# A change to a kernel

A Trainium2 kernel in raw Bass. Each change is traced through the code before it is run; then its result is given, and at the end why.

## The inputs

From the reference program:

~~~python
D_MODEL = 1024
BATCH = 1
SEQ = 256
DEPTH = 1
GRID_W = 64
CTX_LEN = 256
NH_M = 4
DQK_M = D_MODEL // 8
DV_M = D_MODEL // 4
MLSTM_CHUNK = 128
NH_D = 8
DH_D = D_MODEL // 16
Q_BLOCK = 128
ROPE_BASE = 10000.0
N_EXPERTS = 32
TOP_K = 4
D_FF = D_MODEL
SWIGLU_LIMIT = 7.0
SWIGLU_ALPHA = 1.702
EXPERT_BLOCK = 128
NORM_EPS = 1e-6
SPLIT_SIZES = (NH_M * DQK_M, NH_M * DQK_M, NH_M * DV_M, 4 * NH_M, NH_M * DV_M,
               NH_D * 2 * DH_D, NH_D * 2 * DH_D, NH_D * 2 * DH_D, D_MODEL, D_MODEL)
IN_COLS = sum(SPLIT_SIZES)
DEPTH_2 = 2
N_META = 16
BLOCK = 128
PAD = BLOCK - N_META
D_RNN = D_MODEL
LRU_BLOCKS = 8
LRU_BS = D_RNN // LRU_BLOCKS
LRU_C = 8.0
CONV_A = 4
N_Q_HEADS = 16
N_KV_HEADS = 2
HEAD_DIM = 64
Q_PER_KV = N_Q_HEADS // N_KV_HEADS
WINDOW = 128
Q_DIM = N_Q_HEADS * HEAD_DIM
KV_DIM = N_KV_HEADS * HEAD_DIM
EVEN_IN = 2 * D_RNN + Q_DIM + 2 * KV_DIM
EVEN_MIX = D_RNN + Q_DIM
D_SSM = 2 * D_MODEL
SSD_HEADDIM = 64
SSD_HEADS = D_SSM // SSD_HEADDIM
def setup_inputs(seed=0):
    out = dict(first_inputs(seed))
    for name, value in second_inputs(seed + 1).items():
        if name != "x":
            out[name + "_2"] = value
    return out
def setup_inputs(seed=0):
    import zlib
    import numpy as np
    out = dict(_drawn_inputs(seed))
    spreads = {}
    factors = {'mlstm_norm_g': 15.088,
     'diff_norm_g': 9.536,
     'router_b': 3.156,
     'exp_b1': 8.0,
     'exp_b2': 37.553,
     'l0_lru_b_a_2': 40.372,
     'l0_lru_b_x_2': 8.0,
     'l0_ffn_conv_b_2': 5.439,
     'l1_ssm_conv_b_2': 7.747,
     'l1_ffn_conv_b_2': 8.0,
     'norm2_g': 2.673}
    for name, (base, spread) in spreads.items():
        noise = np.random.default_rng([zlib.crc32(name.encode()), seed]).standard_normal(out[name].shape)
        drawn = base * np.exp(spread * noise) if base else spread * noise
        out[name] = jnp.asarray(drawn.astype(out[name].dtype))
    for name, factor in factors.items():
        out[name] = (out[name] * factor).astype(out[name].dtype)
    return out
~~~

## The kernel

This version passes the check below. Parts that the changes do not touch are left out, as marked.

~~~python
import math
from contextlib import ExitStack
import concourse.bass as bass
from concourse import mybir
import numpy as np
F32 = mybir.dt.float32
I32 = mybir.dt.int32
U32 = mybir.dt.uint32
ALU = mybir.AluOpType
ACT = mybir.ActivationFunctionType
AX_X = mybir.AxisListType.X
P = 128
D = 1024
KT = D // P
# ... lines 15 to 17 left out
NH_M, DV_M = 4, 256
NH_D, DH_D = 8, 64
LAM_INIT = 0.8 - 0.6 * math.exp(-0.3 * 0)
GRID_W, ROPE_BASE = 64, 10000.0
NE, TOPK, FF = 32, 4, 1024
LIMIT, ALPHA = 7.0, 1.702
GROUP = 32
# ... lines 25 to 77 left out
META = 16
L = META + T
# ... lines 80 to 82 left out
FT = FF2 // P
# ... lines 84 to 91 left out
R = 6
UW = 2048
NL = 2
def layout(items):
    at, out = 0, {}
# ... lines 97 to 116 left out
        at, n = CONST[name]
# ... lines 118 to 176 left out
        at, n = PARAM[name]
        out[:, at:at + n] = np.asarray(value).reshape(-1, n)
    both = np.stack([i["c"][0], i["c_ctx"]])
# ... lines 180 to 227 left out
def lay_out(i):
# ... lines 229 to 256 left out
    for n in (0, 1):
        out[f"w_up{n}"] = units(interleave(i[f"l{n}_ffn_w_up_2"]))
        out[f"w_down{n}"] = deep_units(i[f"l{n}_ffn_w_down_2"], 2)
    return {name: np.ascontiguousarray(a) for name, a in out.items()}
ARENA = 31744
LATE, LAST = META - 2, META
# ... lines 263 to 269 stand in the diff
    def __init__(self, eng, sem):
        self.eng, self.sem, self.n = eng, sem, 0
# ... lines 272 to 277 left out
        self.eng, self.sem, self.i, self.per, self.n = eng, sem, i, per, 0
# ... lines 279 to 286 left out
        self.unit = self.tile = self.out = self.norm = 0
def program(nc, dram, out):
    with ExitStack() as ctx:
# ... lines 290 to 292 left out
        def sem(name):
            if name not in sems:
                sems[name] = ctx.enter_context(nc.semaphore(name))
            return sems[name]
# ... lines 297 to 303 left out
        bank = ctx.enter_context(nc.psum_tensor("bank", [P, 8, 512], F32))
# ... lines 305 to 320 left out
        def prm(name, a=0, n=1):
            at = PARAM[name][0] + a
            return par[:, at:at + n]
# ... lines 324 to 337 left out
        tail, first_unit = [], {}
# ... lines 339 to 366 left out
        for n, unit in enumerate(order):
# ... lines 368 to 386 left out
        def tile_out(eng, at, last_in_unit):
            if last_in_unit:
                at.unit += 1
                eng.wait_ge(sem("unit_used"), at.unit)
            else:
                at.tile += 1
                eng.wait_ge(sem("tile_done"), at.tile)
            b = at.out % NL
            at.out += 1
            return bank[:, 6 + b, :], sem(f"bank_read{b}")
        def tile_skip(at, last_in_unit):
            if last_in_unit:
                at.unit += 1
            else:
                at.tile += 1
            at.out += 1
        def tile_taken(eng, at, last_in_unit):
            b, n = at.out % NL, at.out // NL + 1
            tile_skip(at, last_in_unit)
            eng.wait_ge(sem(f"bank_read{b}"), n)
        def project(pe, at, n_units, rhs, n, first=None, behind=None, a=0):
# ... lines 408 to 420 left out
        def quarters(s):
            v = ring[:, s, :].rearrange("p (q j c m) -> p c j q m", q=KT // 2, j=2, c=2)
            return v[:, 0, 0], v[:, 0, 1], v[:, 1, 0], v[:, 1, 1]
# ... lines 424 to 426 left out
        def project_seven(pe, at, n_units, a):
            h = (L - a) // 2
            b11, b21, b22 = halves(ub, 0, 0, a), halves(ub, 1, 0, a), halves(ub, 1, 1, a)
            for unit in range(n_units):
                s = slot_filled(pe, at)
                n, at.seven = at.seven, at.seven + 1
                a11, a12, a21, a22 = quarters(s)
                low, mid, high = SEVEN_BANKS[n % 2]
                if n >= 2:
                    pe.wait_ge(sem("seven_read"), n - 1)
# ... lines 437 to 441 left out
                product(low, 0, a11, b11)
# ... lines 443 to 455 stand in the diff
            for unit in range(n_units):
# ... lines 457 to 466 left out
        def project_deep(pe, at, parts, kt, rhs, n, outs=KT, first=None, done=None, a=0):
# ... lines 468 to 483 left out
        def norm_squares(act, src, dst, tiles=KT):
            for k in range(tiles):
                act.activation(dst(k), src(k), ACT.Square).then_inc(sem("squares"), 1)
        def norm_sums(pe, at, sq, n, tiles=KT):
# ... lines 488 to 492 left out
        def norm_root(act, at, dst, n, width, a=0):
# ... lines 494 to 541 left out
        cact = sb("cact", [P, 2 * KT, 16])
# ... lines 543 to 589 left out
        Place.at = 30720
# ... lines 591 to 606 left out
        most_f = take(1)
# ... lines 608 to 611 left out
        order_i = sb("order_i", [P, NE], I32)
        topi = sb("topi", [P, TT, 8], U32)
        most_i = sb("most_i", [P, 1], I32)
        Place.at = 0
# ... lines 616 to 634 left out
        Place.at = second
        up = take(2, 2, L + 2)
        cv = take(2, 2, L)
        gl = take(2, L)
        actF = take(FT, L)
        wsum = take(SUMS, 4, UW // 4)
        usum = take(4, KT // 2, L // 2, at=27136)
        Place.at = second
# ... lines 643 to 667 left out
        lru1 = sb("lru1", [P, KT])
        lru2 = sb("lru2", [P, KT])
        lru3 = sb("lru3", [P, KT])
        nlru = sb("nlru", [P, KT])
# ... lines 672 to 680 left out
        def _(sp):
            def fill(n, src, width):
                if n >= R:
                    sp.wait_ge(sem("unit_used"), n - R + 1)
                sp.dma_start(ring[:, n % R, 0:width], src).then_inc(sem(f"filled{n % R}"), 16)
            sp.dma_start(par[:, :], dram["params"]).then_inc(sem("par_loaded"), 16)
            sp.dma_start(xT, dram["xT"]).then_inc(sem("x_loaded"), 16)
            sp.dma_start(ctxT[:, :, :], dram["ctxT"]).then_inc(sem("x_loaded"), 16)
            sp.dma_start(con[:, 0:FIRST], dram["consts"][:, 0:FIRST]).then_inc(sem("ones_loaded"), 16)
            for n, (src, width) in enumerate(stream):
                fill(n, src, width)
            known = {0: 0}
            for n, (at, j) in enumerate(order):
# ... lines 694 to 700 stand in the diff
                elif s < len(spare):
                    sp.wait_ge(sem("phase"), 4 * 4)
                elif s == ES - 1:
                    sp.wait_ge(sem("merged"), 1)
                else:
                    sp.wait_ge(sem("unit_used"), MOE0 - (MOE0 - 1 - (s - len(spare))) % R)
# ... lines 707 to 713 stand in the diff
                sp.nop().then_inc(sem("more_used"), R)
                with sp.Fori(0, MORE) as b:
                    with sp.Fori(0, NE) as r:
                        e = sp.value_load(order_i[0:1, bass.ds(r, 1)], min_val=0, max_val=NE - 1)
                        for j in range(EU):
                            sp.wait_ge(sem("more_used"), (b * NE + r) * EU + (j + 1))
                            name, c = ("w_e1", j) if j < KT else ("w_e2", j - KT)
                            sp.dma_start(ring[:, j % R, :], dram[name][bass.ds(e, 1), c, :, :].rearrange("a p n -> (a p) n"))\
                              .then_inc(sem(f"expert_filled{j % R}"), 16)
                sp.wait_ge(sem("more_used"), R + MORE * NE * EU)
            with sp.Else():
                sp.nop()
            for j in range(R):
                name, count = last_use[len(spare) + (TAIL0 + j) % R]
                sp.wait_ge(sem(name), count)
                fill(TAIL0 + j, *tail[j])
            for n, (src, width) in enumerate(tail):
                if n >= R:
                    fill(TAIL0 + n, src, width)
            for k in range(0, KT, 2):
                sp.wait_ge(sem("h_ready"), 4 * KT + k + 2)
                sp.dma_start(out[:, k:k + 2, :], xT[:, k:k + 2, :]).then_inc(sem("stored"), 16)
            sp.wait_ge(sem("stored"), 16 * KT // 2)
        @block.scalar
        def _(act):
# ... lines 739 to 745 stand in the diff
                act.activation(sq.rearrange("p a (b c) -> p (a b) c", c=512)[:, k, T:2 * T], ctxT[:, k, :],
                               ACT.Square).then_inc(sem("squares"), 1)
# ... lines 748 to 750 left out
            act.activation(ada[:, 0, :], bank[:, 6, :], ACT.Copy).then_inc(sem("ada_copied"), 1)
            at.unit = KT
            for j in range(2):
                for k in range(KT):
                    act.wait_ge(sem("u_scaled"), KT * j + k + 1)
                    act.activation(u[:, k, j * T:(j + 1) * T], u[:, k, j * T:(j + 1) * T], ACT.Identity,
                                   bias=mod[:, k, j:j + 1]).then_inc(sem("u_ready"), 1)
            def copy_tiles(n_units, dst, width, func=ACT.Copy):
                for n in range(2 * n_units):
                    o, free = tile_out(act, at, n % 2 == 1)
                    act.activation(dst(n), o[:, 0:width], func).then_inc(free, 1)
            def copy_tokens(n_units, dst):
                for n in range(n_units):
                    for t in range(4):
                        o, free = tile_out(act, at, t == 3)
                        act.activation(dst[:, t, n * 256:(n + 1) * 256], o[:, 0:256], ACT.Copy).then_inc(free, 1)
# ... lines 767 to 770 left out
            act.activation(gt1[:, :, :], gt1[:, :, :], ACT.Exp, scale=-1.0).then_inc(sem("gate_step"), 1)
# ... lines 772 to 790 left out
            def gate_copy(n):
                free = tile_out(act, at, n % 2 == 1)[1]
# ... lines 793 to 805 left out
                       .then_inc(sem("ada_copied"), 1)
# ... lines 807 to 809 left out
            act.activation(ada[:, 1, :], bank[:, 6, :], ACT.Copy).then_inc(sem("ada_copied"), 1)
# ... lines 811 to 814 left out
            act.activation(rs8[:, 0:4, :], bank[:, 0:2, :].rearrange("p a (b c) -> p (a b) c", c=T), ACT.Sqrt,
                           bias=cst("eps"), scale=1.0 / DV_M).then_inc(sem("head_root"), 1)
# ... lines 817 to 825 left out
            for h in range(NH_D):
                if h >= 2:
                    act.wait_ge(sem("a_turned"), 2 * (h - 1))
                for j in range(4):
                    act.wait_ge(sem("negmax"), 4 * h + j + 1)
                    act.activation(PA[:, h % 2, j, :], bank[:, j, :], ACT.Exp, bias=nm[:, h % 2, j:j + 1],
                                   scale=DH_D ** -0.5, accum_out=den[:, h % 2, j:j + 1]).then_inc(sem("probs"), 1)
# ... lines 833 to 845 left out
            act.activation(rs8[:, :, :], bank[:, 0:4, :].rearrange("p a (b c) -> p (a b) c", c=T), ACT.Sqrt,
                           bias=cst("eps"), scale=1.0 / (2 * DH_D)).then_inc(sem("head_root"), 1)
# ... lines 848 to 850 left out
            act.wait_ge(sem("bank_read0"), at.out // NL)
# ... lines 852 to 879 left out
            for i, (ka, kb) in enumerate(LEAD_PARTS):
                act.wait_ge(sem("gathered"), i + 1)
                for k in range(ka, kb):
                    ins = act.activation(xe[:, 0, k, 0:LEAD], bank[:, i, (k - ka) * LEAD:(k - ka + 1) * LEAD], ACT.Identity,
                                         bias=mod[:, 24 + k, 0:1])
# ... lines 885 to 915 left out
            def sigmoid(g):
# ... lines 917 to 919 left out
                act.activation(sgm[:, g % 2, :], hg[:, g % 2, :], ACT.Sigmoid, scale=ALPHA).then_inc(sem("sig_ready"), 1)
# ... lines 921 to 928 left out
            for n in range(NI + 2):
                before = ITEMS[n - 1][1] if 1 <= n <= NI else []
                quad, chunk = quad_due(n), chunk_due(n)
                if n == 1:
                    act.wait_ge(sem("bias_step"), 1)
# ... lines 934 to 940 stand in the diff
                if before:
# ... lines 942 to 957 left out
            with act.If(most > 0):
                more_barrier(act, 1)
                with act.Fori(0, MORE) as b:
                    with act.Fori(0, NE) as r:
# ... lines 962 to 970 left out
                        act.wait_ge(sem("more_used"), i * EU + (R + KT))
                        for g in range(2):
                            act.activation(ht[:, g, :], bank[:, 4 + g, :], ACT.Copy).then_inc(sem("ht_ready"), 1)
                        for g in range(2):
                            act.wait_ge(sem("h_biased"), i * 2 + (GROUPS + g + 1))
                            act.activation(sgm[:, g, :], hg[:, g, :], ACT.Sigmoid, scale=ALPHA).then_inc(sem("sig_ready"), 1)
                        act.wait_ge(sem("more_used"), i * EU + (R + EU))
# ... lines 978 to 988 left out
            def first_tiles():
                for k in range(KT):
                    act.wait_ge(sem("x2_ready"), k + 1)
                    act.activation(ym[:, k, META:], xT[:, k, :], ACT.Copy, scale=fin_g[:, k:k + 1]).then_inc(sem("ug_ready"), 1)
                    act.activation(sqb[:, k, META:], xT[:, k, :], ACT.Square, scale=fin_w[:, k:k + 1]).then_inc(sem("squares"), 1)
# ... lines 994 to 1001 left out
                act.activation(rs2, bank[:, 4, 0:T], ACT.Sqrt, bias=cst("eps"), scale=1.0 / D).then_inc(sem("norm_root"), 1)
            def pre_tiles(g, a=0):
                for k in range(KT):
                    act.wait_ge(sem("h_ready"), at.h + k + 1)
                    act.activation(ym[:, k, a:], hT[:, k, a:], ACT.Copy, scale=prm(g, k)).then_inc(sem("ug_ready"), 1)
# ... lines 1007 to 1009 left out
            def result_tiles(parts, g, a=0):
                sqrt_table()
                for k in range(KT):
                    for _ in range(parts - 1):
                        at.unit += 1
                    o, free = tile_out(act, at, True)
                    act.activation(sqb[:, k, a:], o[:, a:L], ACT.Square).then_inc(sem("squares"), 1)
                    act.activation(ym[:, k, a:], o[:, a:L], ACT.Copy, scale=prm(g, k)).then_inc(free, 1)
                norm_root(act, at, rsb[:, a:], L, D, a)
            at.seven = 0
            def seven_first(b, a):
                h = (L - a) // 2
                low = SEVEN_BANKS[at.seven % 2][0]
                at.seven += 1
                at.unit += 1
                act.wait_ge(sem("unit_used"), at.unit)
                act.activation(up[:, b, 0, 2 + a:].rearrange("p (l t) -> p l t", l=2),
# ... lines 1027 to 1042 stand in the diff
                ffn_gelu(FT - 1, a2)
                at.ffn += FT
            def ffn_gelu(j, a):
                act.wait_ge(sem("ffn_conv"), at.ffn + j + 1)
                act.activation(gl[:, j % 2, a:], cv[:, j % 2, 0, a:], ACT.Gelu_apprx_tanh).then_inc(sem("ffn_gelu"), 1)
            at.ffn = 0
# ... lines 1049 to 1055 stand in the diff
                act.activation(rg[:, n, :], bank[:, b, 0:L], ACT.Sigmoid, bias=prm("lru_ba", n))
                act.activation(ig[:, n, :], bank[:, b + 1, 0:L], ACT.Sigmoid, bias=prm("lru_bx", n))\
                   .then_inc(sem("lru_gate_read"), 1)
            for n in range(8):
                if n < 2:
                    tile_skip(at, n % 2 == 1)
                else:
                    o, free = tile_out(act, at, n % 2 == 1)
                    act.activation(xr[:, n, 3:], o[:, 0:L], ACT.Copy).then_inc(free, 1)
                if n >= 3:
                    lru_sigmoids(n - 3)
            def gate_tile(n):
                o, free = tile_out(act, at, n % 2 == 1)
                act.activation(ga[:, n, :], o[:, 0:L], ACT.Copy).then_inc(free, 1)
            for n in range(3):
# ... lines 1071 to 1077 stand in the diff
            act.wait_ge(sem("lru_tanh"), 8)
            for n in range(8):
                act.activation(rg[:, n, :], rg[:, n, :], ACT.Exp, scale=nlru[:, n:n + 1]).then_inc(sem("lru_decay"), 1)
            for n in range(4, 8):
                gate_tile(n)
            act.wait_ge(sem("bank_read0"), at.out // 2)
# ... lines 1084 to 1086 left out
            o, free = tile_out(act, at, False)
            act.activation(k0[:, :], o[:, 0:L], ACT.Copy).then_inc(free, 1)
            act.wait_ge(sem("lru_ratio"), 8)
            act.activation(th[:, :, :], th[:, :, :], ACT.Sqrt, scale=2.0).then_inc(sem("lru_root"), 1)
            o, free = tile_out(act, at, True)
            act.activation(v0[:, 0:2, :], o[:, 0:2 * P].rearrange("p (a b) -> p a b", a=2), ACT.Copy)
            act.activation(v0[0:META, 2, :], o[0:META, 2 * P:3 * P], ACT.Copy).then_inc(free, 1)
            def swa_exp(i):
                act.wait_ge(sem("swa_negmax"), i + 1)
                b = i % 4
                for t, (a, z) in enumerate(swa_spans(i)):
                    act.activation(sc[:, b, a:z], sc[:, b, a:z], ACT.Exp, bias=snm[:, b, t:t + 1],
                                   scale=HD ** -0.5, accum_out=sden[:, b, t:t + 1])
                n = len(swa_spans(i))
                act.activation(ssk[:, b, 0:n], snm[:, b, 0:n], ACT.Exp, bias=prm("sinks", i)).then_inc(sem("swa_exp"), 1)
# ... lines 1102 to 1118 left out
            for j in range(10):
# ... lines 1120 to 1122 left out
                if j < 8:
                    o, free = tile_out(act, at, j % 2 == 1)
# ... lines 1125 to 1144 left out
            for n in range(2, ST):
                o, free = tile_out(act, at, n % 2 == 1)
# ... lines 1147 to 1160 left out
            for n in range(CT):
                o, free = tile_out(act, at, n % 2 == 1)
# ... lines 1163 to 1194 left out
        def _(dve):
# ... lines 1196 to 1199 left out
            def modulation(g, b):
# ... lines 1201 to 1203 left out
                bias = prm("ada_b", 16 * g, 16).rearrange("p (q c) -> p q c", q=4)
# ... lines 1205 to 1269 left out
            def divide(i):
# ... lines 1271 to 1274 left out
                for j in range(2):
                    dst = aout[:, 2 * h + j, :] if d == 0 else tmp[:, j, :]
# ... lines 1277 to 1345 left out
            for p in range(4):
                for branch in range(2):
                    for c in range(2):
                        n = 2 * p + c
                        dve.wait_ge(sem("gate_sig"), 2 * n + branch + 1)
                        o, free = tile_out(dve, at, c == 1)
# ... lines 1352 to 1354 left out
                        else:
                            dve.tensor_tensor(tmg, o[:, 0:T], gb[:, n, :], ALU.mult).then_inc(free, 1)
                            dve.wait_ge(free, (at.out + 1) // NL)
# ... lines 1358 to 1361 left out
            for k in range(8):
                o, free = tile_out(dve, at, k % 2 == 1)
                dve.scalar_tensor_tensor(out=xT[:, k, :], in0=o[:, 0:T], scalar=mod[:, 16 + k, 0:1], in1=xT[:, k, :],
                                         op0=ALU.mult, op1=ALU.add).then_inc(free, 1)
# ... lines 1366 to 1399 left out
            chain(dve.tensor_tensor(rank[0:2 * NE, :], rank[0:2 * NE, :], cst("half")[0:2 * NE, :], ALU.add))
# ... lines 1401 to 1407 stand in the diff
                chain(dve.tensor_tensor(pg[:, t, 0:NE], pg[:, t, 0:NE], chosen[:, t, 0:NE], ALU.mult))
                chain(dve.reduce_sum(gsum[:, t:t + 1], pg[:, t, 0:NE], AX_X))
                chain(dve.reciprocal(gsum[:, t:t + 1], gsum[:, t:t + 1]))
                dve.tensor_scalar(pg[:, t, 0:NE], pg[:, t, 0:NE], gsum[:, t:t + 1], None, ALU.mult)\
# ... lines 1412 to 1418 stand in the diff
            def select(c):
# ... lines 1420 to 1448 left out
            def bias(part, e):
                return b1P[:, part * KT:(part + 1) * KT, e:e + 1].rearrange("p (q c) o -> p c q o", c=2)\
                          .to_broadcast([P, 2, 4, GROUP])
            def activate(g, n, i):
# ... lines 1453 to 1455 left out
                biased = step(dve.tensor_tensor(four(gate), four(bank[:, 6, 0:256]), bias(0, e), ALU.add))
                linear = step(dve.tensor_tensor(four(lin), four(bank[:, 6, 256:512]), bias(1, e), ALU.add))
# ... lines 1458 to 1463 left out
                gated = step(dve.scalar_tensor_tensor(out=lin, in0=lin, scalar=1.0, in1=gate, op0=ALU.add, op1=ALU.mult))
                dve.wait_ge(sem("moe_step"), gated)
# ... lines 1466 to 1468 left out
                dst = actT[:, n % 2, :, i * GROUP:(i + 1) * GROUP] if i < 2 else third[:, :, :]
                dst = dst.rearrange("p (q c) t -> p c q t", c=2)
                dve.tensor_tensor(dst, four(lin), four(sgm[:, g % 2, :]), ALU.mult).then_inc(sem("act_ready"), 1)
            select(0)
            for n in range(NI + 2):
                before = ITEMS[n - 1][1] if 1 <= n <= NI else []
                quad, chunk = quad_due(n), chunk_due(n)
# ... lines 1476 to 1482 stand in the diff
                if before:
# ... lines 1484 to 1490 left out
            with dve.If(most > 0):
# ... lines 1492 to 1494 left out
                for t in range(TT):
                    ins = dve.tensor_tensor(gp[:, t, NE:2 * NE], gp[:, t, NE:2 * NE], over[:, :], ALU.subtract)
                ins.then_inc(sem("more_start"), 1)
                dve.wait_ge(sem("more_start"), 2)
                with dve.Fori(0, MORE) as b:
                    dve.tensor_scalar(gp[:, :, NE:2 * NE], gp[:, :, NE:2 * NE], -2.0 * GROUP, None, ALU.add).then_inc(sem("more_pass"), 1)
                    with dve.Fori(0, NE) as r:
# ... lines 1502 to 1512 left out
                        for g in range(2):
# ... lines 1514 to 1524 left out
                            dst = actT[:, 0, :, g * GROUP:(g + 1) * GROUP].rearrange("p (q c) t -> p c q t", c=2)
# ... lines 1526 to 1539 left out
            def scaled_tile(dst, last_in_unit, a):
                o, free = tile_out(dve, at, last_in_unit)
                dve.tensor_tensor(dst, o[:, a:L], rsb[:, a:], ALU.mult).then_inc(free, 1)
# ... lines 1543 to 1549 left out
            def post_norm(a=0):
                norm_inverse(dve, at, chain, rsb[:, a:])
                for k in range(KT + 1):
                    if k < KT:
                        dve.tensor_tensor(ym[:, k, a:], ym[:, k, a:], rsb[:, a:], ALU.mult).then_inc(sem("post_scaled"), 1)
                    if k > 0:
                        dve.wait_ge(sem("post_scaled"), at.post + k)
                        dve.tensor_tensor(hT[:, k - 1, a:], hT[:, k - 1, a:], ym[:, k - 1, a:], ALU.add)\
                           .then_inc(sem("h_ready"), 1)
                at.post += KT
            def conv(dst, src, w, b, taps, last, a=0):
                chain(dve.tensor_scalar(dst, src[:, a:L], w(0), b, ALU.mult, ALU.add))
                for k in range(1, taps):
                    ins = dve.scalar_tensor_tensor(out=dst, in0=src[:, a + k:k + L], scalar=w(k), in1=dst,
                                                   op0=ALU.mult, op1=ALU.add)
                    if k < taps - 1 or last is None:
                        chain(ins)
                    else:
                        ins.then_inc(last, 1)
            at.seven = 0
            def unit_halves(a):
# ... lines 1571 to 1574 left out
                chain(dve.tensor_tensor(usum[:, 0, :, 0:h], b12, b11, ALU.subtract))
                dve.tensor_tensor(usum[:, 2, :, 0:h], b22, b12, ALU.subtract)
                chain(dve.tensor_tensor(usum[:, 1, :, 0:h], b22, usum[:, 0, :, 0:h], ALU.subtract))
                dve.tensor_tensor(usum[:, 3, :, 0:h], b21, usum[:, 1, :, 0:h], ALU.subtract).then_inc(sem("halves_ready"), 1)
            at.summed = 0
            def weight_sums(unit):
                n, at.summed = at.summed, at.summed + 1
                a11, a12, a21, a22 = quarters(unit % R)
# ... lines 1583 to 1592 stand in the diff
                n, at.seven = at.seven, at.seven + 1
                low, mid, high = SEVEN_BANKS[n % 2]
                at.unit += 1
                dve.wait_ge(sem("seven_first"), at.seven)
                v = up[:, b, :, 2 + a:].rearrange("p c (l t) -> p c l t", l=2)
                start = second + 2 * b * (L + 2) + 2 + a + h
                inner = arena[:, start:start + 2 * (L + 2 - h)].rearrange("p (x t) -> p x t", x=2)[:, :, 0:h]
                def two(b, part):
                    return bank[:, b, part * h:(part + 2) * h].rearrange("p (x t) -> p x t", x=2)
                def both(b, part):
                    return bank[:, b, part * h:(part + 1) * h].unsqueeze(1).to_broadcast([P, 2, h])
                chain(dve.tensor_tensor(v[:, 0], v[:, 0], two(low, 1), ALU.add))
                chain(dve.tensor_tensor(v[:, 1, 0], v[:, 0, 1], bank[:, mid, 0:h], ALU.add))
                chain(dve.tensor_tensor(v[:, :, 1], inner, both(mid, 1), ALU.add))
# ... lines 1607 to 1637 stand in the diff
            at.unit = TAIL0
            at0 = at.out
            chain(dve.memset(xr[:, :, 0:3], 0.0))
            pre_norm(lambda c: xr[:, c, 3:])
            for n in range(8):
                if n < 2:
                    dve.wait_ge(sem(f"bank_read{(at0 + n) % NL}"), (at0 + n) // NL + 1)
                else:
                    o, free = tile_out(dve, at, n % 2 == 1)
                    dve.wait_ge(free, (at.out + 1) // NL)
# ... lines 1648 to 1659 stand in the diff
                chain(dve.tensor_scalar(mix[:, n, :], th[:, n, :], 1.0, None, ALU.add))
                chain(dve.reciprocal(mix[:, n, :], mix[:, n, :]))
# ... lines 1662 to 1748 left out
            for n in range(CT):
                o, free = tile_out(dve, at, n % 2 == 1)
# ... lines 1751 to 1813 left out
        def _(pool):
# ... lines 1815 to 1839 left out
            def add_squares(step, done, a=0):
                for k in range(1, KT - 1):
# ... lines 1842 to 1855 stand in the diff
            at = Count()
            def ada_unit(k, b):
                s = slot_filled(pe, at)
                for q in range(4):
                    mm = pe.matmul(bank[q * 32:(q + 1) * 32, b, :],
                                   cact[:, 2 * k:2 * k + 2, :],
                                   ring[:, s, q * 512:(q + 1) * 512], start=(k == 0), stop=(k == KT - 1))
                mm.then_inc(sem("unit_used"), 1)
                at.unit += 1
            def ada_turn(row, b):
# ... lines 1866 to 1872 stand in the diff
                if n == 2:
# ... lines 1874 to 1876 left out
                    mm = pe.matmul(bank[:, NB_NORM, :], ones, squares[:, k, :], start=(k == 0), stop=(k == KT - 1))
# ... lines 1878 to 1884 stand in the diff
            def u_all(k):
# ... lines 1886 to 1921 left out
            pe.wait_ge(sem("bank_read0"), at.out // 2)
# ... lines 1923 to 1927 left out
            def m_rows(i):
# ... lines 1929 to 1931 left out
                pe.matmul(bank[:, 2 + i % 2, :], cst("ident", h, 1).to_broadcast([P, P]), crow[:, d, :, :],
                          start=True, stop=True).then_inc(sem("m_rows"), 1)
            def gate_tile(n):
# ... lines 1935 to 1937 left out
                pe.wait_ge(sem(f"bank_read{last % NL}"), last // NL + 1)
# ... lines 1939 to 1946 left out
            for i in range(8):
                h = i // 2
                if i < 7:
                    m_rows(i + 1)
# ... lines 1951 to 1957 stand in the diff
                    gate_tile(i)
# ... lines 1959 to 1973 left out
            for k in range(KT):
                pe.wait_ge(sem("squares"), at.norm + k + 1)
                h = k // 2
                mm = pe.matmul(bank[:, h // 2, (h % 2) * T:(h % 2 + 1) * T], ones, sq8[:, k, :],
# ... lines 1978 to 1984 stand in the diff
            pe.matmul(bank[:, 4, 0:2], ones, lamc[:, 0:2], start=True, stop=True).then_inc(sem("lambda_step"), 1)
            arrive(pe)
# ... lines 1987 to 2154 left out
            def w2(n):
                e, groups, first, last = ITEMS[n]
                pe.wait_ge(sem("act_ready"), groups[-1] + 1)
                for j in range(4):
# ... lines 2159 to 2161 left out
                    for c in range(2):
                        k = 2 * j + c
                        for i, g in enumerate(groups):
# ... lines 2165 to 2178 left out
            for n in range(NI + 2):
                before = ITEMS[n - 1][1] if 1 <= n <= NI else []
                quad, chunk = quad_due(n), chunk_due(n)
                if n == 1:
                    pe.wait_ge(sem("bias_loaded"), 32)
# ... lines 2184 to 2190 stand in the diff
                    if n < NI:
                        w1_step(n, k)
# ... lines 2193 to 2283 left out
            with pe.Else():
                pe.nop()
# ... lines 2286 to 2296 left out
                    at.norm += KT
            def result_sum(out):
# ... lines 2299 to 2305 stand in the diff
                      .then_inc(sem("norm_sum"), 1)
                    at.norm += KT
# ... lines 2308 to 2325 left out
            def ffn(a=0, a2=0):
                pre_unit(a)
                for j in range(1, FT):
                    if j in SEVENS:
                        project_seven(pe, at, 1, a)
                    else:
                        project(pe, at, 1, lambda k: ub[:, k, a:], L, first=ub_first if j == 1 else None, a=a)
                at.ub += KT
                at.ffn += FT
                at.a = a2
                project_deep(pe, at, 2, FT // 2, lambda k: actF[:, k, a2:], L, done=result_sum, a=a2,
                             first=lambda k: pe.wait_ge(sem("ffn_act"), at.ffn - FT + k + 1))
# ... lines 2338 to 2541 left out
        chain(dve.scalar_tensor_tensor(out=q, in0=q, scalar=1.0 / n, in1=e, op0=ALU.add, op1=ALU.mult))
    chain(dve.scalar_tensor_tensor(out=q, in0=q, scalar=1.0, in1=s, op0=ALU.add, op1=ALU.mult))
# ... lines 2544 to 2556 left out
~~~

## The check

Each version is built for the chip and then run in the instruction-level simulator with its race detector on. The run must end, and the outputs must be finite and agree with the reference within bounds. A version can fail by a data race, a semaphore race, a deadlock, NaN or inf, wrong values, a read of memory that it has not written, or a refusal by the build. The simulator fills memory that was never written with NaN and refuses most reads of bytes that still belong to an earlier tile. The race detector takes semaphore waits and drains, with what follows from them, as order. Queue order serves between TensorE's matmuls and transposes, except in the row-tile case below; on another engine it does not order a compute instruction's write after an earlier compute instruction's read, whatever the distance. It also counts as data races, when nothing orders them, two engines on one PSUM bank and 32-partition quadrant, reads included; two matmuls from different row tiles of one tiling mode into one bank and quadrant; and two Pool instructions in which different Q7 cores both read or both write the same 16 partitions, the cores being counted from each operand's start partition. A wait on an engine's compute instruction covers its earlier compute instructions. Most reads of SBUF or PSUM bytes last written under another tensor's name are refused, padding included.

## Change 1, to the kernel above

~~~diff
--- before.py
+++ after.py
@@ -263,7 +263,7 @@
 LAST_PHASE = 5
 DECAYS = 6
 MERGE0 = (56, 48, 80)
-SEVENS = range(3, FT - 2, 2)
+SEVENS = range(3, FT - 1)
 SUMS = 2
 SEVEN_BANKS = ((0, 1, 2), (3, 4, 5))
 class Chain:
@@ -443,13 +443,13 @@
                 product(low, 1, a12, b21)
                 pe.wait_ge(sem("halves_ready"), n // len(SEVENS) + 1)
                 product(high, 1, a22, usum[:, 3])
-                pe.wait_ge(sem("sums_ready"), 4 * n + 1)
+                pe.wait_ge(sem("sums_ready"), 3 * n + 1)
                 product(mid, 1, wsum[:, n % SUMS, 0, :].rearrange("p (q m) -> p q m", m=P), usum[:, 0])
-                pe.wait_ge(sem("sums_ready"), 4 * n + 2)
+                pe.wait_ge(sem("sum_pooled"), n + 1)
                 product(mid, 0, wsum[:, n % SUMS, 2, :].rearrange("p (q m) -> p q m", m=P), usum[:, 2])
-                pe.wait_ge(sem("sums_ready"), 4 * n + 3)
+                pe.wait_ge(sem("sums_ready"), 3 * n + 2)
                 product(low, 2, wsum[:, n % SUMS, 1, :].rearrange("p (q m) -> p q m", m=P), usum[:, 1])
-                pe.wait_ge(sem("sums_ready"), 4 * n + 4)
+                pe.wait_ge(sem("sums_ready"), 3 * n + 3)
                 product(high, 0, wsum[:, n % SUMS, 3, :].rearrange("p (q m) -> p q m", m=P), b22).then_inc(sem("unit_used"), 1)
                 at.unit += 1
         def project_tokens(pe, at, n_units, lhs, tiles, behind=None):
@@ -694,7 +694,7 @@
                 s = slot_of[at, j]
                 if at not in known:
                     if len(known) == 1:
-                        sp.wait_ge(sem("order_known"), 1)
+                        sp.wait_ge(sem("route_known"), 1)
                     known[at] = sp.value_load(order_i[0:1, at:at + 1], min_val=0, max_val=NE - 1)
                 if n >= ES:
                     sp.wait_ge(sem(released[n - ES][2]), released[n - ES][3])
@@ -707,7 +707,7 @@
                 name, c = ("w_e1", j) if j < KT else ("w_e2", j - KT)
                 sp.dma_start(slot(s), dram[name][bass.ds(known[at], 1), c, :, :].rearrange("a p n -> (a p) n"))\
                   .then_inc(sem(f"expert_filled{s}"), 16)
-            sp.wait_ge(sem("most_known"), 1)
+            sp.wait_ge(sem("route_known"), 2)
             most = sp.value_load(most_i[0:1, 0:1], min_val=0, max_val=T)
             with sp.If(most > 0):
                 sp.wait_ge(sem("w2_item"), NI)
@@ -739,7 +739,7 @@
             at = Count()
             chain = Chain(act, sem("act_chain"))
             act.wait_ge(sem("par_loaded"), 16)
-            act.activation(cact[:, :, :], prm("c", 0, 16).unsqueeze(2).to_broadcast([P, 16, 16]), ACT.Silu).then_inc(sem("c_ready"), 1)
+            act.activation(cact[:, :, :], prm("c", 0, 16).unsqueeze(2).to_broadcast([P, 16, 16]), ACT.Silu).then_inc(sem("ada_copied"), 1)
             act.wait_ge(sem("x_loaded"), 32)
             for k in range(KT):
                 act.activation(sq.rearrange("p a (b c) -> p (a b) c", c=512)[:, k, 0:T], xT[:, k, :], ACT.Square)
@@ -934,7 +934,7 @@
                     act.activation(b1P[:, :, :], bank[:, 7, :].rearrange("p (a b) -> p a b", a=2 * KT), ACT.Copy)\
                        .then_inc(sem("pgT_ready"), 1)
                 if n == 2:
-                    act.wait_ge(sem("most_known"), 1)
+                    act.wait_ge(sem("route_known"), 2)
                     most = act.value_load(most_i[0:1, 0:1], min_val=0, max_val=T)
                 if 2 <= n:
                     results(n - 2)
@@ -1027,16 +1027,29 @@
                                bank[:, low, 0:h].unsqueeze(1).to_broadcast([P, 2, h]), ACT.Copy).then_inc(sem("seven_first"), 1)
             def ffn(n, a=0, a2=0):
                 pre_tiles(f"f{n}_pre", a)
+                def last_tap(j, c, src):
+                    i = 2 * j + c
+                    act.activation(cv[:, j % 2, c, a2:], src, ACT.Identity, scale=prm(f"f{n}_cw", 2 * 44 + i),
+                                   bias=prm(f"f{n}_cb", i)).then_inc(sem("ffn_tap"), 1)
                 for j in range(FT):
                     if j >= 2:
                         act.wait_ge(sem("ffn_conv"), at.ffn + j - 1)
                     if j in SEVENS:
                         seven_first(j % 2, a)
+                        if j >= 2:
+                            act.wait_ge(sem("ffn_act"), at.ffn + j - 1)
+                        act.wait_ge(sem("seven_read"), at.seven)
+                        for c in range(2):
+                            last_tap(j, c, up[:, j % 2, c, 2 + a2:])
                     for c in range(0 if j in SEVENS else 2):
                         if j == 0:
-                            tile_skip(at, c == 1)
+                            tile_taken(act, at, c == 1)
+                            last_tap(j, c, up[:, 0, c, 2 + a2:])
                         else:
                             o, free = tile_out(act, at, c == 1)
+                            if j >= 2 and c == 0:
+                                act.wait_ge(sem("ffn_act"), at.ffn + j - 1)
+                            last_tap(j, c, o[:, a2:L])
                             act.activation(up[:, j % 2, c, 2 + a:], o[:, a:L], ACT.Copy).then_inc(free, 1)
                     if j >= 1:
                         ffn_gelu(j - 1, a2)
@@ -1049,7 +1062,7 @@
             act.dma_start(wlru[:, :, :, :], dram["w_lru"]).then_inc(sem("lru_loaded"), 16)
             first_tiles()
             chain(act.activation(lru1[:, :], prm("lru_lam", 0, 8), ACT.Abs))
-            act.activation(lru1[:, :], lru1[:, :], ACT.Exp, scale=-1.0).then_inc(sem("lam_exps"), 1)
+            act.activation(lru1[:, :], lru1[:, :], ACT.Exp, scale=-1.0).then_inc(sem("lru_step"), 1)
             def lru_sigmoids(n):
                 act.wait_ge(sem("lru_gates"), n + 1)
                 b = 2 * (n % 2)
@@ -1071,7 +1084,7 @@
                 gate_tile(n)
                 lru_sigmoids(n + 5)
             act.wait_ge(sem("lru_gate_read"), 8)
-            act.wait_ge(sem("nlru_ready"), 1)
+            act.wait_ge(sem("lru_step"), 2)
             for n in range(8):
                 act.activation(th[:, n, :], rg[:, n, :], ACT.Tanh, scale=lru2[:, n:n + 1]).then_inc(sem("lru_tanh"), 1)
             gate_tile(3)
@@ -1401,7 +1414,7 @@
             dve.tensor_scalar(perm[0:2 * NE, :], cst("ranks")[0:2 * NE, :], rank[0:2 * NE, :], None, ALU.is_equal)\
                .then_inc(sem("route_step"), 1)
             dve.wait_ge(sem("route_step"), 5)
-            dve.tensor_copy(order_i[0:1, :], bank[0:1, 7, NE:2 * NE]).then_inc(sem("order_known"), 1)
+            dve.tensor_copy(order_i[0:1, :], bank[0:1, 7, NE:2 * NE]).then_inc(sem("route_known"), 1)
             chain(dve.tensor_tensor(over[0:1, :], bank[0:1, 7, 2 * NE:3 * NE], cst("caps")[0:1, :], ALU.subtract))
             for t in range(TT):
                 dve.wait_ge(sem("gate_exps"), t + 1)
@@ -1412,7 +1425,7 @@
                    .then_inc(sem("gate_ready"), 1)
             chain(dve.reduce_max(most_f[0:1, :], over[0:1, :], AX_X))
             chain(dve.tensor_scalar(most_f[0:1, :], most_f[0:1, :], 0.0, None, ALU.max))
-            dve.tensor_copy(most_i[0:1, :], most_f[0:1, :]).then_inc(sem("most_known"), 1)
+            dve.tensor_copy(most_i[0:1, :], most_f[0:1, :]).then_inc(sem("route_known"), 1)
             chain(dve.tensor_copy(slots[:, :], cst("slot")))
             dve.wait_ge(sem("route_step"), 7)
             chain(dve.tensor_copy(gp[:, :, :], bank[:, 7, 0:4 * NE].rearrange("p (a b) -> p a b", a=TT)))
@@ -1476,7 +1489,7 @@
                 if n == 1:
                     dve.wait_ge(sem("pgT_ready"), 2)
                 if n == 2:
-                    dve.wait_ge(sem("most_known"), 1)
+                    dve.wait_ge(sem("route_known"), 2)
                     most = dve.value_load(most_i[0:1, 0:1], min_val=0, max_val=T)
                 if quad is not None and quad < QUADS - 1:
                     select_gates(quad)
@@ -1583,10 +1596,9 @@
                 s1, s2, s3, s4 = [wsum[:, n % SUMS, i, :].rearrange("p (q m) -> p q m", m=P) for i in range(4)]
                 dve.wait_ge(sem(f"filled{unit % R}"), 16 * (unit // R + 1))
                 dve.tensor_tensor(s1, a21, a22, ALU.add).then_inc(sem("sums_ready"), 1)
-                dve.tensor_tensor(s3, a11, a21, ALU.subtract).then_inc(sem("sums_ready"), 1)
-                dve.wait_ge(sem("sums_ready"), 4 * n + 1)
+                dve.wait_ge(sem("sums_ready"), 3 * n + 1)
                 dve.tensor_tensor(s2, s1, a11, ALU.subtract).then_inc(sem("sums_ready"), 1)
-                dve.wait_ge(sem("sums_ready"), 4 * n + 3)
+                dve.wait_ge(sem("sums_ready"), 3 * n + 2)
                 dve.tensor_tensor(s4, a12, s2, ALU.subtract).then_inc(sem("sums_ready"), 1)
             def seven_tiles(b, a):
                 h = (L - a) // 2
@@ -1607,31 +1619,28 @@
                 dve.tensor_tensor(inner, inner, two(high, 0), ALU.add).then_inc(sem("seven_read"), 1)
                 dve.wait_ge(sem("seven_read"), at.seven)
             def ffn(n, a=0, a2=0):
-                at0 = at.out
                 chain(dve.memset(up[:, :, :, 0:2], 0.0))
                 pre_norm(lambda c: up[:, 0, c, 2 + a:], a)
                 unit_halves(a)
-                def gated(j):
-                    dve.wait_ge(sem("ffn_gelu"), at.ffn + j + 1)
-                    dve.tensor_tensor(actF[:, j, a2:], gl[:, j % 2, a2:], cv[:, j % 2, 1, a2:], ALU.mult)\
-                       .then_inc(sem("ffn_act"), 1)
+                def taps(j, c):
+                    i, dst, src = 2 * j + c, cv[:, j % 2, c, a2:], up[:, j % 2, c, :]
+                    dve.wait_ge(sem("ffn_tap"), 2 * (at.ffn + j) + c + 1)
+                    chain(dve.scalar_tensor_tensor(out=dst, in0=src[:, a2:L], scalar=prm(f"f{n}_cw", i), in1=dst,
+                                                   op0=ALU.mult, op1=ALU.add))
+                    ins = dve.scalar_tensor_tensor(out=dst, in0=src[:, a2 + 1:1 + L], scalar=prm(f"f{n}_cw", 44 + i), in1=dst,
+                                                   op0=ALU.mult, op1=ALU.add)
+                    if c == 1:
+                        ins.then_inc(sem("ffn_conv"), 1)
                 for j in range(FT):
+                    if j in SEVENS:
+                        seven_tiles(j % 2, a)
+                    elif j > 0:
+                        for c in range(2):
+                            tile_taken(dve, at, c == 1)
+                    if j + 2 in SEVENS:
+                        weight_sums(first_unit[f"w_up{n}"] + j + 2)
                     for c in range(2):
-                        if j == 0:
-                            dve.wait_ge(sem(f"bank_read{(at0 + c) % NL}"), (at0 + c) // NL + 1)
-                        elif j not in SEVENS:
-                            o, free = tile_out(dve, at, c == 1)
-                            dve.wait_ge(free, (at.out + 1) // NL)
-                        elif c == 0:
-                            seven_tiles(j % 2, a)
-                        i = 2 * j + c
-                        conv(cv[:, j % 2, c, a2:], up[:, j % 2, c, :], lambda k: prm(f"f{n}_cw", k * 44 + i),
-                             prm(f"f{n}_cb", i), 3, sem("ffn_conv") if c == 1 else None, a2)
-                    if j >= 1:
-                        gated(j - 1)
-                    if j + 3 in SEVENS:
-                        weight_sums(first_unit[f"w_up{n}"] + j + 3)
-                gated(FT - 1)
+                        taps(j, c)
                 at.ffn += FT
             at.ffn = 0
             at.ub = KT
@@ -1648,12 +1657,12 @@
                 conv(xc[:, n, :], xr[:, n, :], lambda k: prm("lru_cw", k * 8 + n), prm("lru_cb", n), 4, sem("xc_ready"))
             for n in range(18):
                 tile_skip(at, n % 2 == 1)
-            dve.wait_ge(sem("lam_exps"), 1)
+            dve.wait_ge(sem("lru_step"), 1)
             log1p(dve, chain, lru1[:, :], lru3[:, :], nlru[:, :])
             chain(dve.tensor_scalar(lru2[:, :], prm("lru_lam", 0, 8), -1.0, 0.0, ALU.mult, ALU.max))
             chain(dve.tensor_tensor(lru2[:, :], lru2[:, :], lru1[:, :], ALU.add))
             chain(dve.tensor_scalar(lru2[:, :], lru2[:, :], LRU_C, None, ALU.mult))
-            dve.tensor_scalar(nlru[:, :], lru2[:, :], -1.0, None, ALU.mult).then_inc(sem("nlru_ready"), 1)
+            dve.tensor_scalar(nlru[:, :], lru2[:, :], -1.0, None, ALU.mult).then_inc(sem("lru_step"), 1)
             chain(dve.tensor_scalar(nsink[:, :], prm("sinks", 0, HEADS2 + 2), -1.0, None, ALU.mult))
             def lru_input(n):
                 dve.wait_ge(sem("lru_tanh"), n + 1)
@@ -1842,14 +1851,33 @@
                     pool.wait_ge(sem("squares"), done + k + 1)
                     pool.tensor_tensor(sqb[:, 0, a:], sqb[:, 0, a:], sqb[:, k, a:], ALU.add).then_inc(sem("square_part"), 1)
                     pool.wait_ge(sem("square_part"), (KT - 2) * step + k)
-                pool.nop().then_inc(sem("square_sum"), 1)
+            def ffn(n, a2):
+                def gated(j):
+                    pool.wait_ge(sem("ffn_gelu"), n * FT + j + 1)
+                    pool.tensor_tensor(actF[:, j, a2:], gl[:, j % 2, a2:], cv[:, j % 2, 1, a2:], ALU.mult).then_inc(sem("ffn_act"), 1)
+                for k, j in enumerate(SEVENS):
+                    unit, m = first_unit[f"w_up{n}"] + j, n * len(SEVENS) + k
+                    a11, a12, a21, a22 = quarters(unit % R)
+                    pool.wait_ge(sem(f"filled{unit % R}"), 16 * (unit // R + 1))
+                    if m >= SUMS:
+                        pool.wait_ge(sem("seven_read"), m - SUMS + 1)
+                    pool.tensor_tensor(wsum[:, m % SUMS, 2, :].rearrange("p (q m) -> p q m", m=P), a11, a21, ALU.subtract)\
+                        .then_inc(sem("sum_pooled"), 1)
+                    if k == 0:
+                        for i in range(j - 2):
+                            gated(i)
+                    gated(j - 2)
+                for j in range(FT - 3, FT):
+                    gated(j)
             add_squares(0, 5 * KT)
+            ffn(0, 0)
             add_squares(1, 7 * KT)
             phase(pool, 5)
             for n in range(ST):
                 pool.wait_ge(sem("ssm_y_read"), n + 1)
                 pool.tensor_tensor(zs[:, n, LATE:], zs[:, n, LATE:], xb[:, n, LATE:], ALU.mult).then_inc(sem("ssm_gated"), 1)
             add_squares(2, 9 * KT + ST, LATE)
+            ffn(1, LAST)
             add_squares(3, 11 * KT + ST, LAST)
         @block.tensor
         def _(pe):
@@ -1866,7 +1894,7 @@
                 for c in range(4):
                     mm = pe.transpose(bank[:, b, c * P:(c + 1) * P], row(c), ident)
                 mm.then_inc(sem("ada_turned"), 1)
-            pe.wait_ge(sem("c_ready"), 1)
+            pe.wait_ge(sem("ada_copied"), 1)
             squares = sq.rearrange("p a (b c) -> p (a b) c", c=512)
             for n in range(KT):
                 ada_unit(n, 6)
@@ -1878,7 +1906,7 @@
                 if n == 5:
                     mm.then_inc(sem("norm_sum"), 1)
             at.norm += KT
-            pe.wait_ge(sem("ada_copied"), 1)
+            pe.wait_ge(sem("ada_copied"), 2)
             ada_turn(lambda c: ada[:, 0, c * P:(c + 1) * P], 7)
             def u_lat(k):
                 return u[:, k, lat]
@@ -1951,7 +1979,7 @@
                 if i % 2 == 1:
                     gate_tile(i)
                 if i == 4:
-                    pe.wait_ge(sem("ada_copied"), 2)
+                    pe.wait_ge(sem("ada_copied"), 3)
                 for n in (2 * i, 2 * i + 1):
                     ada_unit(n % KT, 6)
                 if i % 2 == 0:
@@ -1978,7 +2006,7 @@
                                start=(k % 2 == 0), stop=(k % 2 == 1))
             at.norm += KT
             mm.then_inc(sem("head_sums"), 1)
-            pe.wait_ge(sem("ada_copied"), 3)
+            pe.wait_ge(sem("ada_copied"), 4)
             ada_turn(lambda c: ada[:, 0, c * P:(c + 1) * P], 2)
             ada_turn(lambda c: ada[:, 1, c * P:(c + 1) * P], 3)
             pe.wait_ge(sem("lambda_step"), 1)
@@ -2184,7 +2212,7 @@
                     pe.wait_ge(sem("xe_ready"), NLEAD + 4)
                 if n == 2:
                     pe.wait_ge(sem("bias_loaded"), 32)
-                    pe.wait_ge(sem("most_known"), 1)
+                    pe.wait_ge(sem("route_known"), 2)
                     pe.wait_ge(sem("u2tok_ready"), 2 * TT)
                     most = pe.value_load(most_i[0:1, 0:1], min_val=0, max_val=T)
                 for k in range(KT):
@@ -2299,7 +2327,7 @@
                 if out == KT - 1:
                     a = at.a
                     at.post += 1
-                    pe.wait_ge(sem("square_sum"), at.post)
+                    pe.wait_ge(sem("square_part"), (KT - 2) * at.post)
                     pe.matmul(bank[:, NB_NORM, a:L], ones, sqb[:, 0, a:], start=True, stop=False)
                     pe.wait_ge(sem("squares"), at.norm + KT)
                     pe.matmul(bank[:, NB_NORM, a:L], ones, sqb[:, KT - 1, a:], start=False, stop=True)\
~~~

### Trace

**Step 1. Hunks in order.**
- `SEVENS` becomes `range(3, FT - 1)`, consecutive units. FT = 22, from `k * 44 + i` with i = 2j+c, so j = 3..20, 18 units.
- `project_seven`: `sums_ready` counts 3 per unit; `wsum[.., 2]` is gated by the new `sum_pooled`.
- SP, ACT, DVE, PE: `order_known` and `most_known` merge into `route_known` (1, 2).
- `c_ready` merges into `ada_copied`; PE waits shift by one.
- ACT `ffn`: new `last_tap` writes `cv`, increments `ffn_tap`; new waits on `ffn_act`, `seven_read`; `tile_taken` at j = 0.
- `lam_exps` and `nlru_ready` merge into `lru_step`.
- DVE `weight_sums` loses s3.
- DVE `ffn`: `taps` replaces `conv`; `gated` leaves; `weight_sums` is called for j+2, before the taps.
- Pool: `square_sum` nop removed; new `ffn` writes `wsum[.., 2]` and `actF`.
- PE `result_sum` waits on `square_part`.

**Step 2. `route_known`.** Both increments come from DVE, with `chain` waits between them, so 1 means `order_i` and 2 means `most_i`. Every waiter uses the matching value.

**Step 3. `ada_copied`.** The Silu gives 1. The next increment is the copy of `bank[:, 6, :]`, which depends on `ada_unit` matmuls that follow PE's wait for 1. PE's waits become 1, 2, 3, 4, the last three each the old `ada_copied` value plus one. Waiters on other engines, if any, are in lines left out.

**Step 4. `lru_step`.** ACT gives 1, DVE waits for 1 and then gives 2, ACT waits for 2. The second increment follows the first through DVE's wait, so neither value is ambiguous.

**Step 5. `square_part`.** Each `add_squares` makes KT-2 = 6 increments; PE waits for 6, 12, 18, 24 with `at.post` = 1..4. The increment sits on the add itself, and the counts agree.

**Step 6. Can the DVE look-ahead deadlock?** At trip j DVE runs `seven_tiles(j)`, then `weight_sums(j+2)`, which waits for `filled` of unit j+2. SP fills it after `unit_used` of unit j+2-6, long done. PE at unit j needs sums issued at DVE trip j-2, which needs `seven_first` of j-2, which needs PE's unit j-2. First calls: j = 1 (unit 3, n = 0), j = 2 (unit 4, n = 1); last: j = 18 (unit 20, n = 17). All 18 units get sums, with counts 3n+1..3n+3 matching PE.

**Step 7. `wsum` slots on DVE.** At trip j = 3 (seven 0), `weight_sums(5)` has n = 2 and writes slot 0, which PE read for seven 0. `seven_tiles` waits on `seven_first`, which ACT gives after `unit_used` of that unit, on PE's last product. The overwrite is ordered. DVE's own earlier reads of s1 and s2 are covered by its waits on `sums_ready` and `seven_read`. Slot 1 belongs to seven 1 and is untouched until trip 4.

**Step 8. Pool order.** Pool issues sum(3), gated(0), gated(1), sum(4), gated(2), sum(5) after `seven_read` ≥ 1, gated(3), up to sum(20), gated(18), then gated(19..21) from `range(FT - 3, FT)`. That is 22 `ffn_act` increments in order. gated(j-2) needs `ffn_gelu` of j-2, issued in ACT trip j-1. ACT trip j-1 waits for `ffn_act` ≥ j-2, which is gated(j-3), issued before sum(j). sum(j) waits for `seven_read` of unit j-2, which needs `seven_first` of ACT trip j-2, itself needing `ffn_conv` of j-4 and sum(j-2). ACT trip 2 needs gated(0), which stands behind sum(3), which needs only `filled`. No cycle forms. All Pool operands are SBUF on 128 partitions, one core per 16. The slot overwrite waits for `seven_read` ≥ m-1, downstream of PE's read.

**Step 9. First Pool write to `wsum`: is the space free?** `wsum`, `actF`, `up` and `cv` are placed at `Place.at = second`, and `Place.at = second` is set again for another group, so they share bytes with mixer buffers. Before the change, the first `wsum` write was on DVE after `pre_norm`, that is after the mixer. Pool's first write (m = 0) waits only for `filled` of unit `w_up0`+3, and follows `add_squares(0)`.
- `add_squares(0, 5 * KT)` waits for `squares` up to 5·KT+7, the squares of output tiles 1..6 of the mixer's result projection. These come from ACT after PE finished those units; PE had waited for its inputs, so mixer work feeding them is complete.
- The fill waits for `unit_used` of unit `w_up0`-3, also a unit of that projection.
- PE may still read the projection's input for the last output tile. Whether that input overlaps `wsum` is decided in lines left out (616 to 634).
- `wsum` starts at second + 4(L+2) + 4L + 2L + 22L, about 8.7K elements in with L = 272, and ends 4096 later.
- For layer 1, `add_squares(2)` precedes `ffn(1)` in the same way. The overlap stays open as a risk.

**Step 10. Space.** No buffer grows. Semaphores: five names go (`order_known` and `most_known` to one, `c_ready`, one LRU name, `square_sum`: four net), and two arrive (`ffn_tap`, `sum_pooled`). The count falls.

**Step 11. ACT `last_tap` into `cv[j%2]`.** Earlier readers are DVE taps (`ffn_conv` ≥ j-1 waited), Pool gated(j-2) on c = 1 (`ffn_act` ≥ j-1 waited), and ACT's own `ffn_gelu(j-2)` on c = 0. That gelu is covered because gated(j-2) waited on `ffn_gelu`. For j = 0, 1 of layer 1 the last use under the name `cv` lies in layer 0, before its down projection. At j = 0 `tile_taken` waits for `bank_read`, given by DVE's `scaled_tile` write of `up[:, 0, c]`. In seven trips `seven_read` ≥ `at.seven` covers DVE's final writes to `up`. `ffn_tap` counts 2j+c+1 and matches DVE.

**Step 12. `gl[j%2]`.** `ffn_gelu(j-1)` overwrites what gated(j-3) read; the wait in trip j or j-1 covers it. The final `ffn_gelu(21)` needs gated(19); trip 21 waited for `ffn_act` ≥ 20. Covered.

**Step 13. `up` overwrites.** `seven_first(j%2)` writes `up[b, 0]` after `ffn_conv` ≥ j-1. ACT's own `last_tap(j-2)` read of `up[b]` precedes DVE's `ffn_tap` wait and so `ffn_conv`. DVE's writes to `up[b, 1]` follow `seven_first`. Every reader is covered.

**Step 14. DVE `taps`.** c = 0's second tap carries no increment, but `ffn_conv` on c = 1 covers earlier DVE instructions, so the gelu read is ordered. Tap indices: w0 on `src[a2:L]`, w1 on `src[a2+1:1+L]`, w2 on `up[2+a2:]`, equal to `o[:, a2:L]` when a ≤ a2. This is the old sum in another order.

**Step 15. PSUM.** ACT reads `o` twice, and `free` sits on the second read. PE waits for `seven_read` ≥ n-1 before reusing a bank triple, which suffices for alternation at consecutive units. ACT reads `low` before DVE through `seven_first`. ACT trip j+1 reads the other triple. Trip 21 uses bank 6/7 through `project`, with tile counters on ACT and DVE advanced alike (`tile_taken` keeps the second of the old pair of waits, the one on `free`).

**Step 16. Ring slot.** Pool reads `a11`, `a21`; PE's `unit_used` follows its `sum_pooled` wait, so the refill is ordered after Pool's read.

**Step 17. Forecast.** No printed line gives a certain fault. The riskiest new access is Pool's first `wsum[:, 0, 2, :]` write; the printed lines order it by `pool.wait_ge(sem("squares"), done + k + 1)` in `add_squares`, which leaves only the last projection tile outside. A race there is possible if its input overlaps; otherwise the version should pass. Added rounding from more seven-product units is a smaller risk.

Verdict before the run: it passes the check (chance of passing: 62 in 100).

### Result

The version passed the check. It also gave the right result on a Trainium2 chip.

## Why change 1 passed

A near version failed with a data race:

~~~text
PsumBankConflict: PSUM bank conflict (core 0): PE WRITE(bank) and the earlier Activation READ(bank) both use PSUM bank 6, partitions 0-31, and nothing orders them: the earlier instruction is Activation instruction #897 and engine PE is only synchronized with Activation instructions through #893.
Prior Instruction I-4859 : ACT Activation out=[dt.float32@arena_set+8440:[[31744, 128], [1, 272]]] in=[dt.float32@bank_set+3072:[[4096, 128], [1, 272]], dt.float32@par_set+404:[[848, 128], [1, 1]], dt.float32@par_set+360:[[848, 128], [1, 1]], 0] func=ActivationFunctionType.Identity  update:S[ffn_tap]++1
[cut]
~~~

From that version to this one:

~~~diff
--- before.py
+++ after.py
@@ -1048,9 +1048,8 @@
                         else:
                             o, free = tile_out(act, at, c == 1)
-                            act.activation(up[:, j % 2, c, 2 + a:], o[:, a:L], ACT.Copy)
                             if j >= 2 and c == 0:
                                 act.wait_ge(sem("ffn_act"), at.ffn + j - 1)
                             last_tap(j, c, o[:, a2:L])
-                            act.nop().then_inc(free, 1)
+                            act.activation(up[:, j % 2, c, 2 + a:], o[:, a:L], ACT.Copy).then_inc(free, 1)
                     if j >= 1:
                         ffn_gelu(j - 1, a2)
@@ -1638,5 +1637,5 @@
                     elif j > 0:
                         for c in range(2):
-                            tile_skip(at, c == 1)
+                            tile_taken(dve, at, c == 1)
                     if j + 2 in SEVENS:
                         weight_sums(first_unit[f"w_up{n}"] + j + 2)
~~~

The easiest place to break was the release of PSUM banks 6 and 7 in ACT's `ffn`, where `last_tap(j, c, o[:, a2:L])` adds a second reader of the bank. This version puts `then_inc(free, 1)` on `act.activation(up[:, j % 2, c, 2 + a:], o[:, a:L], ACT.Copy)`, an engine instruction issued after `last_tap`. By the check's rule, a wait on an engine's compute instruction covers its earlier compute instructions, so the PE's wait on `bank_read` (likely in `project`, left out) covers both reads.

The near version released the bank with `act.nop().then_inc(free, 1)`. The Trainium skill, PSUM — Partial Sum Buffer, states that a nop is a sequencer instruction whose increment can fire before earlier instructions complete. The message matches: the prior instruction is an Identity activation updating `S[ffn_tap]`, reading `bank_set+3072` (6 × 512, bank 6) over 272 columns, so `last_tap` of layer 0, likely c = 0 and j = 1 (the parity of `at.out`, which picks the bank, rests on lines left out). PE was synchronized only through #893, the read being #897. The same page says such an overlap raises `PSUM_COLLISION` and mostly gives wrong reads; no chip run of the near version is shown.

With the copy now last, `ffn_tap` no longer covers the write of `up`; `tile_taken(dve, at, c == 1)` waits on `bank_read` and orders DVE's `taps` after it.

The trace in hindsight. Steps 14 to 16 closed the main risks; step 15 decided it: "`free` sits on the second read". It did not say that the carrier is an engine instruction, nor that `tile_taken` also guards DVE's read of `up`.

Step 10 is loose in one count: "five names go"; six go (`order_known`, `most_known`, `c_ready`, `lam_exps`, `nlru_ready`, `square_sum`) and four arrive, a net fall of two, so its finding stands.

Step 9 rested on left-out lines; the run settles its doubt, since no race was reported on Pool's first `wsum` write. Steps 3, 6 (`first_unit`), 11 (`pre_norm`) and 15 (`project`) also leaned on left-out lines. The rounding doubt of step 17 is settled for these inputs.

To carry over. When a second ScalarE read of a PSUM tile is added, check that the semaphore freeing the bank rides on the last engine instruction that reads it, on a later one or on a drain behind it, not on a nop with no wait or drain before it that covers the reads, and that every consumer of the copy still waits on the increment of that copy, of a later engine instruction or of a drain behind it, or on an increment of any engine that follows such a wait or drain.
